# A change to a kernel

A Trainium2 kernel in raw Bass. Each change is traced through the code before it is run; then its result is given, and at the end why.

## The inputs

From the reference program:

~~~python
D_MODEL = 2048
BATCH = 1
SEQ = 256
DEPTH = 2
DEC_BATCH = 8
DEC_SEQ = 8
PAST_LEN = 2048
PAGE_SIZE = 128
N_META = 16
N_EVEN = (DEPTH + 1) // 2
N_ODD = DEPTH // 2
D_A = D_MODEL // 2
H_A = 8
BS_A = D_A // H_A
CONV_A = 4
C_RG = 8.0
D_B = D_MODEL // 2
H_B = 8
DK_B = D_B // H_B
DV_B = D_B // H_B
CHUNK_B = 64
LB_FLOOR = 1e-30
D_C = D_MODEL // 2
GROUP_C = 16
G_C = D_C // GROUP_C
P_C = 64
D_FF = ((8 * D_MODEL // 3 + 127) // 128) * 128
CONV_F = 3
EPS = 1e-6
EVEN_SPLITS = (D_A, D_A, D_B, D_B, D_B, D_B)
EVEN_SPLIT_IDX = tuple(int(v) for v in np.cumsum(EVEN_SPLITS)[:-1])
kernel_name = "hybrid_rglru_hgrn2_s5_convffn_step"
F32 = jnp.float32
~~~

The reference program's inputs, by name, type and shape:

~~~text
x_prompt: float32 [1, 256, 2048]
x_sample: float32 [8, 8, 2048]
state_a_conv: float32 [1, 8, 3, 1024]
state_a_h: float32 [1, 8, 1024]
state_b_S: float32 [1, 8, 8, 128, 128]
state_c_re: float32 [1, 8, 64, 64]
state_c_im: float32 [1, 8, 64, 64]
state_ffn_conv: float32 [2, 8, 2, 5504]
meta_tokens: float32 [16, 2048]
g_mix: float32 [2, 2048]
w_in_e: float32 [1, 2048, 6144]
conv_a_w: float32 [1, 4, 1024]
conv_a_b: float32 [1, 1024]
w_ra: float32 [1, 8, 128, 128]
b_ra: float32 [1, 8, 128]
w_ia: float32 [1, 8, 128, 128]
b_ia: float32 [1, 8, 128]
lam_a: float32 [1, 1024]
lb_logits: float32 [1, 1024]
gn_b: float32 [1, 1024]
w_out_e: float32 [1, 2048, 2048]
w_in_c: float32 [1, 2048, 1024]
lam_re: float32 [1, 64, 64]
lam_im: float32 [1, 64, 64]
log_dt: float32 [1, 64]
bmat_re: float32 [1, 64, 64, 16]
bmat_im: float32 [1, 64, 64, 16]
cmat_re: float32 [1, 64, 16, 64]
cmat_im: float32 [1, 64, 16, 64]
d_skip: float32 [1, 1024]
w_glu_v: float32 [1, 1024, 2048]
w_glu_g: float32 [1, 1024, 2048]
g_ffn: float32 [2, 2048]
w_up: float32 [2, 2048, 5504]
w_gate: float32 [2, 2048, 5504]
conv_f_w: float32 [2, 3, 5504]
conv_f_b: float32 [2, 5504]
w_down: float32 [2, 5504, 2048]
g_final: float32 [2048]
~~~

## The kernel

This version passes the check below. Parts that the changes do not touch are left out, as marked.

~~~python
import numpy as np
import concourse.bass as bass
from concourse import mybir
from contextlib import ExitStack
F32 = mybir.dt.float32
F32R = mybir.dt.float32r
U32 = mybir.dt.uint32
ALU = mybir.AluOpType
ACT = mybir.ActivationFunctionType
ds = bass.ds
P = 128
D = 2048
DC = D // P
META, SEQ = 16, 256
TP = META + SEQ
NS, LS = 8, 8
T = TP + NS * LS
# ... lines 18 to 29 left out
CH = 16
STEP = 4
BLK = 1 + CH + NS
# ... lines 33 to 35 left out
PCH = TP // CH
# ... lines 37 to 61 left out
        self.eng, self.sem, self.base, self.k, self.i, self.per = eng, sem, 0, 0, None, 0
# ... lines 63 to 123 left out
def build(nc, a, o):
    PH, _ = plan()
    ctx = ExitStack()
    with ctx:
        def sb(name, shape, dt=F32):
            return ctx.enter_context(nc.sbuf_tensor(name, shape, dt))
        def sem(name):
            return ctx.enter_context(nc.semaphore(name))
        X = sb("X", [P, DC, T])
        raw = sb("raw", [P, RING, TW])
        wh = sb("wh", [P, RING, TW], F32R)
        wl = sb("wl", [P, RING, TW], F32R)
        prm = sb("prm", [P, PCOLS])
        ident = sb("ident", [P, P])
        ones = sb("ones", [P, P])
        masks = sb("masks", [P, 4])
        rs = sb("rs", [P, T])
        ssq = sb("ssq", [P, T])
        sq = sb("sq", [P, T])
        hlast = sb("hlast", [P, 1 + NS, HEADS])
        ncva = sb("ncva", [P, 1 + NS, 3, HEADS])
        tiny = sb("tiny", [P, 12, HEADS])
        rate, lbm, oml = tiny[:, 0, :], tiny[:, 1, :], tiny[:, 2, :]
        arena = nc.sbuf_base
        arena += -arena % 32
        def place(name, shape, at, dt=F32):
            t = nc.alloc_sbuf_tensor_at(name, shape, dt, offset=arena + at)
            size = 4 * int(np.prod(shape[1:]))
            assert arena + at + size <= nc.sbuf_usable_end, (name, arena + at + size - nc.sbuf_usable_end)
            return t, at + size + (-size % 32)
        act, at_h = place("act", [P, 16, 2, T], 0, F32R)
        h, at_u = place("h", [P, DC, 2, T], at_h, F32R)
        def union(at, *items):
            out = []
            for name, shape in items:
                t, at = place(name, shape, at)
# ... lines 160 to 171 stand in the diff
        UPW = 2 + TP + NS * (2 + LS)
        UP, CV, GT, AC, SF, NCF, srow, orow = union(
            at_u, ("UP", [P, UPW]), ("CV", [P, UPW]), ("GT", [P, T]), ("AC", [P, T]),
            ("SF", [P, NS * 2, FFC]), ("NCF", [P, 1 + NS, 2, FFC]), ("srow", [P, 6, P]), ("orow", [P, 7, P]))
        BT, BX, st5 = union(0, ("BT", [P, 8, STEP, 2, P]), ("BX", [P, 2, 8, P]), ("st5", [P, NS, 2, PAIRS]))
        cq, = union(14 * slot_bytes, ("cq", [P, PAIRS, C5]))
        cp, = union(at_u + 11424, ("cp", [P, PAIRS, C5]))
        m0, m1 = union(0, ("m0", [P, 2, QUARTER * BLK]), ("m1", [P, 2, QUARTER * BLK]))
        SCt, g0, g1 = union(8 * slot_bytes, ("SCt", [P, 2, PAIRS, PCH]), ("g0", [P, 2, 3, 4, PAIRS]), ("g1", [P, 2, 3, 4, PAIRS]))
        ys5, = union(8 * slot_bytes + 4352, ("ys5", [P, YS_RING, T]))
        CT3 = BX.rearrange("p r j n -> p (r j) n").rearrange("p (j r) n -> p j r n", r=2)
        xs, CT4, SC, fin5 = union(at_h, ("xs", [P, 2, PAIRS, XW]), ("CT4", [P, 8, 2, P]), ("SC", [P, PCH, 2, PAIRS]),
                                  ("fin5", [P, 1 + NS, 2, PAIRS]))
        cpq, = union(at_h + 4 * (2 * PAIRS * XW + 16 * P), ("cpq", [P, 2, 2, PAIRS, C5]))
        io5o, = union(4 * 16 * P * STEP, ("io5o", [2 * PAIRS, 9, P]))
        U5, K5 = union(at_u, ("U5", [P, 8, STEP * XW]), ("K5", [P, STEP, 8, 2 * C5]))
        sp5, = union(at_u, ("sp5", [P, SPREAD_RING, 2, QUARTER, 4, CH]))
        sq5, = union(at_u + 4 * 8 * STEP * XW, ("sq5", [P, 2, QUARTER, 3, CH]))
        bp, bq = union(at_u + 4 * 8 * STEP * XW, ("bp", [P, PAIRS, C5]), ("bq", [P, PAIRS, C5]))
        A64 = ncva.rearrange("p s r c -> p (s r c)")[:, 0:3 * PAIRS].rearrange("p (k q) -> p k q", k=3)
        at_f = at_u + 18080
        CT1, CT2, C0, B2, AP5, eye5 = union(
            at_f, ("CT1", [P, 8, 2, P]), ("CT2", [P, 8, 2, P]), ("C0", [P, 2, PAIRS, C5]), ("B2", [P, 2, PAIRS, C5]),
            ("AP5", [P, 3, len(POWERS), PAIRS]), ("eye5", [P, 2 * C5]))
        tw5, = union(at_u + 11424, ("tw5", [P, 2, PAIRS]))
        r5, CN, io5, Bn = union(at_f, ("r5", [PAIRS, 16, P]), ("CN", [P, 2, 8, P5]), ("io5", [2 * PAIRS, NS, P]),
                                ("Bn", [P, 2, PAIRS, C5]))
        CX, = union(at_f, ("CX", [P, 2, 8, P]))
        CTs5 = (CT1, CT2, CT3, CT4)
        GS, VT = union(at_u, ("GS", [P, T]), ("VT", [P, T]))
        yg, yo = union(at_u, ("yg", [P, 2, T]), ("yo", [P, 3, D]))
        wide = [ctx.enter_context(nc.psum_tensor(f"banks{4 * i}", [P, 4, 512], F32)) for i in range(2)]
        bank = [wide[i // 4][:, i % 4, :] for i in range(8)]
        BA = (bank[3], bank[4])
        BM = (bank[5], bank[6])
        BO = bank[7]
        XB = (*bank[1:5], bank[6], bank[0])
        RB = (bank[5], bank[3], bank[4], bank[6])
        TB = bank[4:8]
        landed = [sem(f"landed{s}") for s in range(RING)]
        rounded = sem("rounded")
        split = sem("split")
        used = sem("used")
        evac = sem("evac")
        h_hi, h_lo = sem("h_hi"), sem("h_lo")
        act_hi, act_lo = sem("act_hi"), sem("act_lo")
        ssq_added = sem("ssq_added")
        ms_done = sem("ms_done")
        ms_inv = sem("ms_inv")
        rstd = sem("rstd")
        dchain, pchain = sem("dchain"), sem("pchain")
        consts_in, gains_in, rows_in = sem("consts_in"), sem("gains_in"), sem("rows_in")
        x_in = [sem(f"x_in{g}") for g in range(4)]
        rows_t, rows_c = sem("rows_t"), sem("rows_c")
        x_t, tok_sq, diag_made = sem("x_t"), sem("tok_sq"), sem("diag_made")
        once = sem("once")
        lam_v, lam_a = sem("lam_v"), sem("lam_a")
        out_dma = sem("out_dma")
        sg, sk, gated = sem("sg"), sem("sk"), sem("gated")
        lv_ready, lv_done, lv_taken = sem("lv_ready"), sem("lv_done"), sem("lv_taken")
        ks_end, tvm, masks_made = sem("ks_end"), sem("tvm"), sem("masks_made")
        conv_in, ct, xc, gates, gates_read = sem("conv_in"), sem("ct"), sem("xc"), sem("gates"), sem("gates_read")
# ... lines 234 to 239 stand in the diff
        up_in, cv0, cv2, gelu, prod = sem("up_in"), sem("cv0"), sem("cv2"), sem("gelu"), sem("prod")
        sf_in, sf_t, sf_c = sem("sf_in"), sem("sf_t"), sem("sf_c")
        nc_t, nc_c, nc_v = sem("nc_t"), sem("nc_c"), sem("nc_v")
        in5, a5v, a5a, t5, x5, x5a, x5v, st_in = (sem(n) for n in ("in5", "a5v", "a5a", "t5", "x5", "x5a", "x5v", "st_in"))
        a_made, b2_made, cx_made, c0_made, ap_made, ct_made = (sem(n) for n in ("a_made", "b2_made", "cx_made", "c0_made", "ap_made", "ct_made"))
        ct4_zero, ct4_made = sem("ct4_zero"), sem("ct4_made")
        u5_zero, bx_made, bx_used, bt_t, bt_c, k_spread, k_made = (
            sem(n) for n in ("u5_zero", "bx_made", "bx_used", "bt_t", "bt_c", "k_spread", "k_made"))
        scan5, kconv, quarters, fourth, carried, ends5, spread5, fin_made, fs_t, fs_c, y_made, y5g = (
            sem(n) for n in ("scan5", "kconv", "quarters", "fourth", "carried", "ends5", "spread5", "fin_made", "fs_t", "fs_c", "y_made", "y5g"))
        gsig = sem("gsig")
        yg_done, y_t, y_c = sem("yg_done"), sem("y_t"), sem("y_c")
        block = ctx.enter_context(nc.Block())
        flat = lambda x: x.rearrange("(c p) -> c p", p=P)
        rowsets = [
            [(a["g_mix"].rearrange("l (c p) -> (l c) p", p=P), 32), (a["g_ffn"].rearrange("l (c p) -> (l c) p", p=P), 32),
             (flat(a["g_final"]), 16)],
            *[[(a["conv_f_w"].rearrange("l k (c p) -> (l k c) p", p=P)[86 * q:86 * q + 86], 86)] for q in range(3)],
            [(a["conv_f_b"].rearrange("l (c p) -> (l c) p", p=P), 86)],
            [(a["conv_a_w"][0].rearrange("k (c p) -> (k c) p", p=P), 32), (flat(a["conv_a_b"][0]), 8),
             (a["b_ra"][0], 8), (a["b_ia"][0], 8), (flat(a["lam_a"][0]), 8), (flat(a["lb_logits"][0]), 8),
             (flat(a["gn_b"][0]), 8), (flat(a["d_skip"][0]), 8)],
            [(a["state_a_h"][0].rearrange("s (c p) -> (s c) p", p=P), 64)],
            *[[(a["state_a_conv"][0].rearrange("s r (c p) -> (s r c) p", p=P)[96 * q:96 * q + 96], 96)] for q in range(2)],
        ]
        def x_columns(eng, g):
            xp, xsm = a["x_prompt"][0], a["x_sample"].rearrange("s t d -> (s t) d")
            cols = slice(g * (D // 4), (g + 1) * (D // 4))
            for t, r0, r1, src in ((0, 0, META, a["meta_tokens"]), (0, META, P, xp[0:P - META]), (1, 0, P, xp[P - META:2 * P - META]),
                                   (2, 0, META, xp[2 * P - META:SEQ]), (2, META, META + NS * LS, xsm)):
# ... lines 270 to 278 left out
        def padded(t, start, pitch):
            return t[:, start:start + NS * pitch].rearrange("p (s w) -> p s w", w=pitch)
        def samples(t):
            return t[:, TP:T].rearrange("p (s w) -> p s w", w=LS)
        def decays(h):
            if h == 1:
                return FM[:, 0:T]
            at, n = DECAYS[h]
            return FT[:, at:at + n]
        def level_cols(h):
            return T if h <= 4 else TP if h == 8 else TP - CH
# ... lines 290 to 292 left out
        XAs, CTs = padded(XA, 3 + TP, 3 + LS), padded(CT, 3 + TP, 3 + LS)
        UPs, CVs = padded(UP, 2 + TP, 2 + LS), padded(CV, 2 + TP, 2 + LS)
        NORMS = {"head": 0, "up00": 1, "win": 2, "up10": 3, "final": 4}
        def by_block(t):
            prompt = t[:, 0:TP].rearrange("p (c i e) -> p e i c", i=CH // STEP, e=STEP)
            return prompt[:, :, 1:4, :], prompt[:, :, 0, :], t[:, TP:T].rearrange("p (s b e) -> p e b s", b=LS // STEP, e=STEP)
# ... lines 299 to 327 left out
        def _(e):
            e.dma_start(ident[:], a["c_ident"]).then_inc(consts_in, 16)
# ... lines 330 to 373 left out
        def _(e):
            sc = nc.scalar
            def round_tile(ph, i, j):
                e.wait_ge(landed[j % RING], (ph.slot_use(i, j) + 1) * 16)
                e.wait_ge(used, ph.tile(i, j) + 1 + RING)
                sc.activation(wh[:, j % RING, :], raw[:, j % RING, :], ACT.Copy).then_inc(rounded, 1)
            def hi_of_x(ph, i, r, g, c):
                e.wait_ge(evac, ph.group(i, r) + 1 + BANK_CREDIT)
                sc.activation(part(h, c, 0), one(X, c), ACT.Copy, scale=prm[:, ds(c + g, 1)]).then_inc(h_hi, 1)
# ... lines 383 to 390 left out
            def row_columns(q):
                w = (80, 86, 86, 86, 86, 88, 64, 96, 96)[q]
                c0 = (0, 80, 166, 252, 338, 424, 512, 576, 672)[q]
                e.wait_ge(rows_t, q + 1)
                sc.activation(prm[:, c0:c0 + w], RB[q % 4][:, 0:w], ACT.Copy).then_inc(rows_c, 1)
            def round_first(j):
                e.wait_ge(landed[j], 16)
                sc.activation(wh[:, j, :], raw[:, j, :], ACT.Copy).then_inc(rounded, 1)
            row_columns(0)
            e.wait_ge(rows_c, 1)
            for g in range(4):
                for c in range(4 * g, 4 * g + 4):
                    e.wait_ge(x_t, c + 1)
                    sc.activation(h[:, c, 0, :], XB[c % 6][:, 0:T], ACT.Copy, scale=col("g_mix", c)).then_inc(h_hi, 1)
# ... lines 405 to 422 left out
            def head(i, ended):
                n = i + 1
                for j in range(12):
                    round_tile(ph, i, j)
                    if ended:
                        end_of(i - 1, j)
                    if ended and j == 0:
                        output_taken(i - 1)
                    if j == 1:
                        e.wait_ge(evac, ph.group(i, 0) + 1 + BANK_CREDIT)
                        sc.activation(FM[:], FZ[:], ACT.Sigmoid).then_inc(sg, 1)
                        sc.activation(K[:, 0:T], FZ[:], ACT.Sigmoid, scale=-1.0).then_inc(sk, 1)
                    if j == 7:
                        e.wait_ge(conv_in, n)
                        sc.activation(CT[:, 0:360], XA[:, 3:363], ACT.Identity, scale=dcol("conv_a_w", i, 24),
                                      bias=dcol("conv_a_b", i)).then_inc(ct, 1)
                    if j == 8:
                        e.wait_ge(vt, n)
                        sc.activation(TV[:, 0:2, :], BO[:, 0:256].rearrange("p (a n) -> p a n", a=2), ACT.Copy)
                        sc.activation(TV[0:80, 2, :], BO[0:80, 256:384], ACT.Copy).then_inc(tv_copied, 1)
                    if j == 9:
                        e.wait_ge(evac, ph.group(i, 4) + 1 + BANK_CREDIT)
                        sc.activation(SB[:], GB[:], ACT.Sigmoid).then_inc(sbg, 1)
                    if j == 10:
                        e.wait_ge(gates, n)
                        sc.activation(RT[:], BM[0][:, 0:T], ACT.Sigmoid, bias=dcol("b_ra", i))
                        sc.activation(IG[:], BM[1][:, 0:T], ACT.Sigmoid, bias=dcol("b_ia", i)).then_inc(gates_read, 1)
                        e.wait_ge(gates_read, n)
                        sc.activation(AA[:], RT[:], ACT.Exp, scale=tiny[:, 0, ds(i, 1)]).then_inc(aa, 1)
                        sc.activation(CT[:, 0:T], RT[:], ACT.Tanh, scale=tiny[:, 0, ds(i, 1)]).then_inc(th, 1)
# ... lines 453 to 458 stand in the diff
                sc.activation(W[:], BO[:, 0:T], ACT.Square).then_inc(oo, 1)
            def end_of(i, j):
                n = i + 1
                if j == 0:
                    e.wait_ge(kt, n)
                    sc.activation(TK[:, 0:2, :], BM[0][:, 0:256].rearrange("p (a n) -> p a n", a=2), ACT.Copy)
                    sc.activation(TK[0:80, 2, :], BM[0][0:80, 256:384], ACT.Copy).then_inc(tk_copied, 1)
                    e.wait_ge(evac, ph.group(i, 5) + 1 + BANK_CREDIT)
                    sc.activation(GA[:], GA[:], ACT.Gelu_apprx_tanh).then_inc(ga, 1)
                if j == 1:
                    e.wait_ge(u_ready, i * 3 + 3)
                    e.wait_ge(s_out, i * 32 + 16)
                    sc.activation(SR[:], BA[0][:, 0:P], ACT.Copy).then_inc(sr_copied, 1)
                if j == 2:
                    e.wait_ge(oa, n)
                    sc.activation(part(act, i * 2, 0), HH[:], ACT.Copy).then_inc(act_hi, 1)
                if j == 5:
                    e.wait_ge(oinv, n)
                    sc.activation(SB[:], SB[:], ACT.Sqrt).then_inc(osq, 1)
                if j == 6:
                    e.wait_ge(ob, n)
                    sc.activation(part(act, i * 2 + 1, 0), OB[:], ACT.Copy).then_inc(act_hi, 1)
                    e.wait_ge(s_done, n * NS + NS)
                    e.wait_ge(sr_copied, n)
                    e.dma_start(o["p_b_S"][0, 0, ds(i, 1)].rearrange("a k v -> k (a v)"), SR[:]).then_inc(s_out, 16)
                    e.dma_start(o["s_b_S"][0, :, ds(i, 1)].rearrange("s a k v -> k s (a v)"), SS[:]).then_inc(s_out, 16)
            head(0, False)
            with e.Fori(1, HEADS) as i:
# ... lines 487 to 506 left out
            def past_copied(l, qs):
                for q in qs:
                    w = min(P, 688 - q * P)
                    e.wait_ge(sf_t, l * 6 + q + 1)
                    sc.activation(SF.rearrange("p a f -> p (a f)")[:, q * P:q * P + w], TB[q % 4][:, 0:w], ACT.Copy).then_inc(sf_c, 1)
            def last_copied(l, qs):
                for q in qs:
                    w = min(P, 774 - q * P)
                    e.wait_ge(nc_t, 3 + l * 7 + q + 1)
                    sc.activation(orow[0:w, q, :], TB[q % 4][0:w, 0:P], ACT.Copy).then_inc(nc_c, 1)
            with e.Fori(2, 4) as i:
                wout(i)
            for q in range(3):
                w = (P, 216 - P, 72)[q]
                e.wait_ge(nc_t, q + 1)
                sc.activation(orow[0:w, q, :], TB[q][0:w, 0:P], ACT.Copy).then_inc(nc_c, 1)
# ... lines 523 to 533 left out
            def ffn(l, gnext):
                for p, (f0, n) in enumerate(PARTS):
                    ph = PH[f"up{l}{p}"]
                    cc = l * FFC + f0
                    def up(i, first=False):
                        for j in range(4):
# ... lines 540 to 550 left out
                            if j == 3:
                                e.wait_ge(prod, i + (cc + 1))
                                sc.activation(part(act, i, 0), AC[:], ACT.Copy).then_inc(act_hi, 1)
# ... lines 554 to 586 left out
            def poles(b, j):
# ... lines 588 to 597 left out
                if (b, j) == (4, 0):
                    e.wait_ge(t5, 2)
                    for r in range(2):
                        for hb in range(2):
                            for g in range(2):
                                rowsl = slice(g * P5, (g + 1) * P5)
                                src = bank[3 + 2 * r + hb][rowsl].rearrange("p (q g c) -> p q g c", g=2, c=C5)[:, :, g, :]
                                sc.activation(C0[rowsl, r, 16 * hb:16 * hb + 16, :], src, ACT.Copy)
                    e.wait_ge(t5, 3)
                    sc.activation(st5.rearrange("p s r k -> p (s r k)"), bank[2], ACT.Copy).then_inc(c0_made, 1)
# ... lines 608 to 612 left out
            for i in range(4):
                for j in range(4):
# ... lines 615 to 617 left out
                    if (i, j) in BX_COPIED:
                        k = BX_COPIED.index((i, j))
                        for b in range(4):
                            r, hb = b // 2, b % 2
                            e.wait_ge(bt_t, 4 * k + b + 1)
                            sc.activation(BT[:, 4 * hb:4 * hb + 4, k, r, :], bank[2 + b].rearrange("p (j n) -> p j n", j=4),
                                          ACT.Copy).then_inc(bt_c, 1)
            e.wait_ge(bx_used, STEP)
            for g in range(2):
                ins = sc.activation(K5.rearrange("p k j n -> p (k j) n")[:, :, g * C5:(g + 1) * C5],
                                    bank[6].rearrange("p (m c) -> p m c", c=C5), ACT.Copy, scale=masks[:, g:g + 1])
            ins.then_inc(k_spread, 1)
            for j in range(8):
                e.wait_ge(x5, j + 1)
                take_x(lambda to, x: sc.activation(to, x, ACT.Copy), j).then_inc(x5a, 1)
            e.wait_ge(scan5, 4)
            sc.activation(fin5[:, 1:1 + NS].rearrange("p s r q -> p r q s"), xs[:, :, :, XW - NS:XW], ACT.Copy)
            e.wait_ge(quarters, 1)
            sc.activation(SCt[:, :, :, 0:PCH:4], SC[:, 0:PCH:4].rearrange("p c r q -> p r q c"), ACT.Copy).then_inc(fourth, 1)
            sc.activation(fin5[:, 0], SC[:, PCH - 1], ACT.Copy).then_inc(fin_made, 1)
# ... lines 638 to 640 left out
            def ends(u):
                q = slice(u * QUARTER, (u + 1) * QUARTER)
                sc.activation(sp5[:, u % SPREAD_RING, :, :, 3, :], SCt[:, :, q, 0:CH], ACT.Copy).then_inc(ends5, 1)
            for u in range(SPREAD_RING):
                ends(u)
            for k in range(8):
# ... lines 647 to 655 left out
                sc.activation(act[:, k, 0, :], ys, ACT.Copy).then_inc(act_hi, 1)
# ... lines 657 to 668 left out
            for s in range(9):
                e.wait_ge(fs_t, s + 1)
                sc.activation(io5o[:, s, :], BM[s % 2][0:2 * PAIRS, 0:P], ACT.Copy).then_inc(fs_c, 1)
# ... lines 672 to 684 left out
            for c in range(DC):
                e.wait_ge(y_t, c + 1)
                sc.activation(yo[:, 0:2, c * P:(c + 1) * P], bank[c % 2][:, 0:256].rearrange("p (a n) -> p a n", a=2), ACT.Copy)
                sc.activation(yo[0:64, 2, c * P:(c + 1) * P], bank[c % 2][0:64, 256:384], ACT.Copy).then_inc(y_c, 1)
                if c % 4 == 3:
                    c0, c1 = (c - 3) * P, (c + 1) * P
                    e.wait_ge(y_c, c + 1)
                    e.dma_start(o["y_prompt"][0, 0:P, c0:c1], yo[:, 0, c0:c1]).then_inc(out_dma, 16)
                    e.dma_start(o["y_prompt"][0, P:2 * P, c0:c1], yo[:, 1, c0:c1]).then_inc(out_dma, 16)
                    e.dma_start(o["y_sample"].rearrange("s t d -> (s t) d")[:, c0:c1], yo[0:64, 2, c0:c1]).then_inc(out_dma, 16)
# ... lines 695 to 697 left out
        def _(e):
# ... lines 699 to 705 left out
            with e.Fori(0, HEADS) as i:
                n = i + 1
                e.dma_start(WR[:, 0, :], a["w_ra"][0, ds(i, 1)].rearrange("a k n -> k (a n)")).then_inc(wr_in, 16)
                e.dma_start(WR[:, 1, :], a["w_ia"][0, ds(i, 1)].rearrange("a k n -> k (a n)")).then_inc(wr_in, 16)
# ... lines 710 to 716 left out
                gp.tensor_tensor(QF[:], Q[:], FM[:], ALU.mult).then_inc(lv_ready, 1)
                for s in range(1, NLV - 1):
# ... lines 719 to 721 left out
                    if h < 128:
                        q, k = halves_of(QF[:, 0:cols], h, 1), halves_of(K[:, 0:cols], h, 0)
                        gp.tensor_tensor(q, q, by(0), ALU.mult).then_inc(lv_ready, 1)
                        gp.tensor_tensor(k, k, by(1), ALU.mult).then_inc(lv_ready, 1)
                    else:
                        gp.tensor_tensor(K[:, 0:P], K[:, 0:P], decays(h)[:, 1:2].to_broadcast([P, P]), ALU.mult).then_inc(lv_ready, 1)
                    if s == 5:
                        e.wait_ge(s_done, i * NS + NS)
                        e.wait_ge(s_out, i * 32 + 16)
                        f = decays(8)[:, 2 * PCH:2 * PCH + NS]
                        ends = st.mark(gp.tensor_tensor(FE[:], f, ones[:, 0:NS], ALU.mult))
                        e.dma_start(SS[:], a["state_b_S"][0, :, ds(i, 1)].rearrange("s a k v -> k s (a v)")).then_inc(ss_in, 16)
                e.wait_ge(lv_done, i * NLV + NLV)
                e.wait_ge(lv_ready, i * LVR + LVR)
                gp.tensor_tensor(K[:, 0:TP - CH], K[:, 0:TP - CH], decays(CH)[:, PCH - 1:PCH].to_broadcast([P, TP - CH]), ALU.mult)                     .then_inc(ks_end, 1)
                st.need(ends)
                e.wait_ge(tv_copied, n)
                gp.tensor_tensor(TVM[0:80], TV[0:80, 2:3, :].to_broadcast([80, NS // 2, P]),
                                 M4[0:80].unsqueeze(2).to_broadcast([80, NS // 2, P]), ALU.mult).then_inc(tvm, 1)
                e.wait_ge(gates_read, n)
                st.then(gp.tensor_tensor(IG[:], IG[:], XC[:], ALU.mult))
                e.wait_ge(mu, n)
                gp.tensor_tensor(IG[:, 1:T], IG[:, 1:T], RT[:, 1:T], ALU.mult).then_inc(b_ready, 1)
# ... lines 745 to 836 left out
        def _(e):
# ... lines 838 to 842 left out
                    .then_inc(split, 1)
            def multiplied(ph, i, j):
                e.wait_ge(used, ph.tile(i, j) + 1 + CREDIT)
            def lo_of_x(c, g, hn):
                e.wait_ge(h_hi, hn)
                hi = part(h, c, 0).bitcast(F32)
                v.scalar_tensor_tensor(out=part(h, c, 1), in0=one(X, c), scalar=prm[:, ds(c + g, 1)], in1=hi,
                                       op0=ALU.mult, op1=ALU.subtract).then_inc(h_lo, 1)
            def norm_inverse(n):
                e.wait_ge(ms_done, n + 1)
                st.then(v.tensor_scalar(rs[:], BO[:, 0:T], 1.0 / D, EPS, ALU.mult, ALU.add))
                v.reciprocal(rs[:], rs[:]).then_inc(ms_inv, 1)
                e.wait_ge(rstd, n + 1)
            v.memset(tiny[:, 11, 0:1], 0.0).then_inc(split, CREDIT)
            v.memset(tiny[:, 11, 1:2], 0.0).then_inc(used, CREDIT)
            v.memset(tiny[:, 11, 2:3], 0.0).then_inc(evac, BANK_CREDIT)
            v.memset(tiny[:, 11, 3:4], 0.0).then_inc(inter, 1)
            v.memset(tiny[:, 11, 4:5], 0.0).then_inc(s_done, NS)
            v.memset(tiny[:, 11, 5:6], 0.0).then_inc(s_out, 16)
            v.memset(ones[:], 1.0)
            v.memset(AT[:], 0.0)
            e.wait_ge(consts_in, 16)
            for w in EM_AT:
                n = P // (2 * w)
                at = EM_AT[w]
                st.then(v.tensor_reduce(EM[:, at:at + n], halves_of(ident[:], w, 0), mybir.AxisListType.X, ALU.add))
                v.tensor_copy(EM[:, at + n:at + 2 * n], EM[:, at:at + n])
# ... lines 870 to 875 stand in the diff
            ins.then_inc(masks_made, 1)
            def split_first(j):
                e.wait_ge(rounded, j + 1)
                v.tensor_tensor(wl[:, j, :], raw[:, j, :], wh[:, j, :].bitcast(F32), ALU.subtract).then_inc(split, 1)
            for c in range(DC):
                e.wait_ge(h_hi, c + 1)
                v.tensor_copy(X[:, c, :], XB[c % 6][:, 0:T])
                v.scalar_tensor_tensor(out=h[:, c, 1, :], in0=XB[c % 6][:, 0:T], scalar=col("g_mix", c),
                                       in1=h[:, c, 0, :].bitcast(F32), op0=ALU.mult, op1=ALU.subtract).then_inc(h_lo, 1)
                if c in (11, 14):
                    split_first((c - 11) // 3)
            e.wait_ge(tok_sq, 4)
            v.tensor_reduce(tss[:, 0:2], tsq[:, 0:2, :], mybir.AxisListType.X, ALU.add)
            st.then(v.tensor_reduce(tss[0:80, 2:3], tsq[0:80, 2:3, :], mybir.AxisListType.X, ALU.add))
            for t, n in enumerate((P, P, T - 2 * P)):
                ins = v.tensor_scalar(DG[0:n, t, 0:n], ident[0:n, 0:n], tss[0:n, t:t + 1], None, ALU.mult)
            ins.then_inc(diag_made, 1)
            v.memset(XA[:, 0:3], 0.0)
            v.memset(K[:, T:3 * P], 0.0).then_inc(once, 1)
            for j in (2, 3):
                split_first(j)
            norm_inverse(0)
            lam = prm[:, COL["lam_a"]:COL["lam_a"] + HEADS]
            lb = prm[:, COL["lb"]:COL["lb"] + HEADS]
            e.wait_ge(rows_c, 9)
            st.then(v.scalar_tensor_tensor(out=tiny[:, 3, :], in0=lam, scalar=-1.0, in1=lam, op0=ALU.mult, op1=ALU.max))
            v.tensor_tensor(tiny[:, 5, :], lb, lb, ALU.subtract).then_inc(lam_v, 1)
# ... lines 903 to 929 left out
            def head(i, ended):
                n = i + 1
                def level(s):
# ... lines 933 to 936 left out
                    if h < P:
                        v.memset(EM[:, 331 + s:332 + s], 0.0)
                    if h == 0:
                        v.copy_predicated(AT[:, 0:2 * P].rearrange("p (a n) -> p a n", a=2),
                                          ident[:].bitcast(U32).unsqueeze(1).to_broadcast([P, 2, P]),
                                          src[:, 0:2 * P].rearrange("p (a n) -> p a n", a=2)).then_inc(lv_taken, 1)
                        ins = v.copy_predicated(AT[0:80, 2 * P:T], ident[0:80, 0:80].bitcast(U32), src[0:80, 2 * P:T])
                    elif h < P:
                        cols = level_cols(h)
                        nb = cols // (2 * h)
                        ins = v.copy_predicated(halves_of(AT[:, 0:cols], h, 1),
                                                EM[:, EM_AT[h]:EM_AT[h] + nb].bitcast(U32).unsqueeze(2).to_broadcast([P, nb, h]),
                                                src[:, 0:cols // 2].rearrange("p (b w) -> p b w", w=h))
                    elif h == P:
                        ins = v.tensor_copy(AX[:, 0:P], src[:, 0:P])
                    else:
                        ins = v.tensor_copy(AX[:, P:P + 2 * CH], src[:, 0:2 * CH])
                    ins.then_inc(lv_taken, 1)
                for j in range(12):
                    if ended and j == 0:
                        end_of(i - 1, -1)
                    if j == 2:
                        e.wait_ge(sk, n)
                        st.then(v.tensor_scalar(FM[:], FM[:], tiny[:, 2, ds(i, 1)], tiny[:, 1, ds(i, 1)], ALU.mult, ALU.add))
                        v.tensor_scalar(K[:, 0:T], K[:, 0:T], tiny[:, 2, ds(i, 1)], None, ALU.mult).then_inc(gated, 1)
# ... lines 962 to 968 left out
                    if j == 1:
                        take(i, FZ[:], 0)
                    if j == 3:
                        take(i, Q[:], 1)
                        if not ended:
                            decay_rates()
                    if j == 5:
                        take(i, V[:], 2)
                    if j == 7:
                        multiplied(ph, i, 7)
                        pv = bank[ph.bank(3)][:, 0:T]
                        v.tensor_tensor(XA[:, 3:3 + TP], pv[:, 0:TP], rs[:, 0:TP], ALU.mult)
                        v.tensor_tensor(XAs[:, :, 3:3 + LS], samples(pv), samples(rs), ALU.mult).then_inc(evac, 1)
# ... lines 982 to 984 left out
                        v.tensor_copy(ncva[:, 0, :, ds(i, 1)].rearrange("p r c -> p (r c)"), XA[:, TP:TP + 3])
                        v.tensor_copy(ncva[:, 1:1 + NS, :, ds(i, 1)].rearrange("p s r c -> p s (r c)"), XAs[:, :, LS:LS + 3])
                        e.wait_ge(ct, n)
                        for k in (2, 1):
                            st.then(v.scalar_tensor_tensor(out=CT[:, 0:360], in0=XA[:, k:k + 360], scalar=dcol("conv_a_w", i, 8 * k),
                                                           in1=CT[:, 0:360], op0=ALU.mult, op1=ALU.add))
                        v.scalar_tensor_tensor(out=XC[:, 0:TP], in0=XA[:, 0:TP], scalar=dcol("conv_a_w", i), in1=CT[:, 0:TP],
                                               op0=ALU.mult, op1=ALU.add)
                        v.scalar_tensor_tensor(out=samples(XC), in0=XAs[:, :, 0:LS], scalar=dcol("conv_a_w", i),
                                               in1=CTs[:, :, 0:LS], op0=ALU.mult, op1=ALU.add).then_inc(xc, 1)
                    if j == 9:
                        take(i, GB[:], 4)
                    if j == 9:
                        e.wait_ge(sbg, n)
                        st.then(v.scalar_tensor_tensor(out=GB[:], in0=GB[:], scalar=dcol("gn_b", i), in1=SB[:],
                                                       op0=ALU.mult, op1=ALU.mult))
                    if j == 10:
                        e.wait_ge(th, n)
                        st.then(v.tensor_tensor(RT[:], AA[:], AA[:], ALU.mult))
                        v.scalar_tensor_tensor(out=RT[:], in0=RT[:], scalar=1.0, in1=CT[:, 0:T], op0=ALU.add, op1=ALU.mult) \
                            .then_inc(t_in, 1)
            def chain(i):
                e.wait_ge(u_ready, 3 * i + 3)
                e.wait_ge(inter, i + 2)
                for u in range(NS):
                    kv, at = (BM[0], u) if u < 2 else (BM[1], u - 2) if u < 6 else (BO, u - 6)
                    v.scalar_tensor_tensor(out=SS[:, u, :], in0=SS[:, u, :], scalar=FE[:, u:u + 1],
                                           in1=kv[:, at * P:(at + 1) * P], op0=ALU.mult, op1=ALU.add) \
                        .then_inc(s_done, 1)
            def end_of(i, j):
                n = i + 1
                if j == -1:
                    take(i, GA[:], 5)
                if j == 1:
                    e.wait_ge(b_ready, n)
                    h0 = prm[:, COL["a_h"]:COL["a_h"] + 64].rearrange("p (s c) -> p s c", c=HEADS)[:, :, ds(i, 1)].rearrange("p s c -> p (s c)")
                    st.then(v.tensor_tensor(HH[:, 0:NS], AA[:, TP:T:LS], h0, ALU.mult))
                    st.then(v.tensor_tensor(IG[:, TP:T:LS], IG[:, TP:T:LS], HH[:, 0:NS], ALU.add))
                    st.then(v.memset(AA[:, TP:T:LS], 0.0))
                    st.then(v.tensor_tensor_scan(HH[:], AA[:], IG[:], 0.0, ALU.mult, ALU.add))
                    v.tensor_copy(hlast[:, 0, ds(i, 1)], HH[:, TP - 1:TP])
                    st.then(v.tensor_copy(hlast[:, 1:1 + NS, ds(i, 1)].rearrange("p s c -> p (s c)"), HH[:, TP + LS - 1:T:LS]))
                    e.wait_ge(ga, n)
                    v.tensor_tensor(HH[:], HH[:], GA[:], ALU.mult).then_inc(oa, 1)
                if j == 2:
                    chain(i)
                if j == 3:
                    e.wait_ge(act_hi, i * 2 + 1)
                    v.tensor_tensor(part(act, i * 2, 1), HH[:], part(act, i * 2, 0).bitcast(F32), ALU.subtract).then_inc(act_lo, 1)
                if j == 5:
                    e.wait_ge(oms, n)
                    st.then(v.tensor_scalar(SB[:], BO[:, 0:T], 1.0 / P, EPS, ALU.mult, ALU.add))
                    v.reciprocal(SB[:], SB[:]).then_inc(oinv, 1)
                if j == 6:
                    e.wait_ge(osq, n)
                    st.then(v.tensor_tensor(OB[:], OB[:], SB[:], ALU.mult))
                    v.tensor_tensor(OB[:], OB[:], GB[:], ALU.mult).then_inc(ob, 1)
                    e.wait_ge(act_hi, i * 2 + 2)
                    v.tensor_tensor(part(act, i * 2 + 1, 1), OB[:], part(act, i * 2 + 1, 0).bitcast(F32), ALU.subtract).then_inc(act_lo, 1)
# ... lines 1044 to 1071 left out
            def poles(b, j):
# ... lines 1073 to 1114 left out
                if (b, j) == (2, 3):
# ... lines 1116 to 1130 left out
                    v.tensor_reduce(eye5[:], ident[:].rearrange("p (q c) -> p c q", q=4), mybir.AxisListType.X, ALU.add) \
                        .then_inc(cx_made, 1)
            def ffn(l, gnext, norm_next):
                for p, (f0, n) in enumerate(PARTS):
# ... lines 1135 to 1138 left out
                    def up(i, first=False):
                        for j in range(4):
# ... lines 1141 to 1148 left out
                            if j == 1:
                                multiplied(ph, i, 1)
                                pv = bank[0][:, 0:T]
                                v.tensor_tensor(UP[:, 2:2 + TP], pv[:, 0:TP], rs[:, 0:TP], ALU.mult)
                                v.tensor_tensor(UPs[:, :, 2:2 + LS], samples(pv), samples(rs), ALU.mult).then_inc(evac, 1)
# ... lines 1154 to 1156 left out
                                v.tensor_copy(NCF[:, 0, :, ds(i + f0, 1)].rearrange("p r f -> p (r f)"), UP[:, TP:TP + 2])
                                v.tensor_copy(NCF[:, 1:1 + NS, :, ds(i + f0, 1)].rearrange("p s r f -> p s (r f)"), UPs[:, :, LS:LS + 2])
# ... lines 1159 to 1163 left out
                            if j == 3:
# ... lines 1165 to 1168 left out
                                v.tensor_tensor(AC[:, 0:TP], GT[:, 0:TP], CV[:, 0:TP], ALU.mult)
                                v.tensor_tensor(samples(AC), samples(GT), CVs[:, :, 0:LS], ALU.mult).then_inc(prod, 1)
# ... lines 1171 to 1233 left out
            def scan_quarter(u):
                q = slice(u * QUARTER, (u + 1) * QUARTER)
                e.wait_ge(x5a, 2 * u + 2)
                for i in range(1, 4):
                    n = PCH if i == 1 else PCH + NS
# ... lines 1239 to 1266 left out
            enters = lambda r: SC[:, 0:CH:4, r, :].unsqueeze(1).to_broadcast(full)
# ... lines 1268 to 1281 left out
            def spread(u):
# ... lines 1283 to 1285 left out
                full = [P, QUARTER, 3, CH]
                S = lambda r: SCt[:, r, q, 0:CH].unsqueeze(2).to_broadcast(full)
# ... lines 1288 to 1325 left out
        def _(e):
# ... lines 1327 to 1347 left out
            def mean_squares(n):
                e.wait_ge(ssq_added, n * DC)
                pe.matmul(BO[:, 0:T], ones[:], ssq[:], start=True, stop=True).then_inc(ms_done, 1)
            def token_mean_squares():
                e.wait_ge(diag_made, 1)
                e.wait_ge(masks_made, 1)
                for t, n in enumerate((P, P, T - 2 * P)):
                    ins = pe.matmul(BO[:, t * P:t * P + n], ones[0:n, :], DG[0:n, t, 0:n], start=True, stop=True)
                ins.then_inc(ms_done, 1)
            def rows_turned(q):
                w = (80, 86, 86, 86, 86, 88, 64, 96, 96)[q]
                pe.transpose(RB[q % 4][:, 0:w], rows[0:w, q, :], ident[0:w, 0:w]).then_inc(rows_t, 1)
# ... lines 1360 to 1362 left out
            for c in range(DC):
# ... lines 1364 to 1367 left out
                for t in range(3):
                    n = (P, P, T - 2 * P)[t]
                    ins = pe.transpose(XB[c % 6][:, t * P:t * P + n], xin[0:n, t, c * P:(c + 1) * P], ident[0:n, 0:n])
                ins.then_inc(x_t, 1)
            ph = ph_head = PH["head"]
            def level(i, s):
# ... lines 1374 to 1381 left out
                key = lambda k: K[:, k * P:(k + 1) * P]
                if h == 0:
                    for k, w in enumerate((P, P, T - 2 * P)):
                        ins = pe.matmul(out[:, k * P:k * P + w], key(k), Q[:, k * P:k * P + w], start=True, stop=True)
                elif h < P:
                    for k in range(3 if h <= 8 else 2):
                        w = min(P, level_cols(h) - k * P)
                        ins = pe.matmul(out[:, k * P // 2:(k * P + w) // 2].rearrange("p (b w) -> p b w", w=h), key(k),
                                        halves_of(QF[:, k * P:k * P + w], h, 1), start=True, stop=True)
                elif h == P:
                    ins = pe.matmul(out[:, 0:P], key(0), QF[:, P:2 * P], start=True, stop=True)
                else:
                    for k in range(2):
                        ins = pe.matmul(out[:, k * CH:(k + 1) * CH], key(k), QF[:, 2 * P:TP], start=True, stop=True)
                ins.then_inc(lv_done, 1)
            def head(i, ended):
                n = i + 1
                for j in range(12):
                    if j % 2 == 0:
                        free(ph, i, j // 2)
                    if not ended and j == 0:
                        e.wait_ge(h_lo, DC - 4)
                    if not ended and j == 1:
                        token_mean_squares()
                        e.wait_ge(h_lo, DC)
                    half = None
                    if j in LV_HALF:
                        half = lambda: level(i, LV_HALF[j])
                    elif j == 0 and ended:
                        half = lambda: keys_turned(i - 1)
                    tile(ph, i, j, 8, from_h(8 * (j % 2)), ph.bank(j // 2), j % 2 == 0, j % 2 == 1, half)
                    if not ended and j == 1:
                        e.wait_ge(rows_in, 16 * 16)
                        for q in range(1, 9):
                            if q >= 5:
                                e.wait_ge(rows_c, q - 3)
# ... lines 1418 to 1423 stand in the diff
                        if ended:
                            e.wait_ge(oinv, i)
                        e.wait_ge(evac, ph.group(i, 2) + 1 + BANK_CREDIT)
                        for k in range(3):
                            w = min(P, T - k * P)
                            ins = pe.transpose(BO[0:w, k * P:(k + 1) * P], V[:, k * P:k * P + w], ident[:])
                        ins.then_inc(vt, 1)
                    if j == 9:
                        e.wait_ge(xc, n)
# ... lines 1433 to 1438 stand in the diff
                for k in range(3):
                    w = min(P, T - k * P)
                    ins = pe.transpose(BM[0][0:w, k * P:(k + 1) * P], K[:, k * P:k * P + w], ident[:])
                ins.then_inc(kt, 1)
            def end_of(i, j):
                n = i + 1
# ... lines 1445 to 1460 stand in the diff
                    e.wait_ge(tvm, n)
                    e.wait_ge(oo, n)
                    if isinstance(i, int):
                        e.wait_ge(oinv, n)
                    for k, rn in enumerate((P, P, CH)):
                        pe.matmul(BA[0][:, 0:P], TK[0:rn, k, :], TV[0:rn, k, :], start=k == 0, stop=k == 2)
                    for out, r0, rn, m0, mn in ((BM[0], 0, 32, 0, 2), (BM[1], 32, 32, 0, 4), (BO, 64, 16, 2, 2)):
                        ins = pe.matmul(out[:, 0:mn * P], TK[r0:r0 + rn, 2, :],
                                        TVM[r0:r0 + rn, m0:m0 + mn, :].rearrange("p m v -> p (m v)"), start=True, stop=True)
                        ins.then_inc(u_ready, 1)
                if j == 3:
                    e.wait_ge(sr_copied, n)
                if j == 5:
                    e.wait_ge(oo, n)
                    if not isinstance(i, int):
                        e.wait_ge(s_done, n * NS + NS)
                    pe.matmul(BO[:, 0:T], ones[:], W[:], start=True, stop=True).then_inc(oms, 1)
            head(0, False)
            with e.Fori(1, HEADS) as i:
                head(i, True)
            def mixed(half):
                return lambda k: (act[:, 2 * k + half, 0, :], act[:, 2 * k + half, 1, :])
            ph = PH["wout"]
            e.wait_ge(evac, ph.group(0, 0) + BANK_CREDIT)
            for t in range(8):
                half = None
                if t == 0:
                    half = lambda: keys_turned(HEADS - 1)
# ... lines 1489 to 1501 left out
            def past_turned(l, qs):
                for q in qs:
# ... lines 1504 to 1506 left out
                    pe.transpose(TB[q % 4][:, 0:w], srow[0:w, q, :], ident[0:w, 0:w]).then_inc(sf_t, 1)
            def last_turned(l, qs):
                flat = NCF.rearrange("p s r f -> p (s r f)")
                for q in qs:
# ... lines 1511 to 1513 left out
                    pe.transpose(TB[q % 4][0:w, 0:P], flat[:, q * P:q * P + w], ident[:]).then_inc(nc_t, 1)
# ... lines 1515 to 1517 left out
            for q, src in enumerate((flatn[:, 0:P], flatn[:, P:216], hlast.rearrange("p s c -> p (s c)"))):
                pe.transpose(TB[q][0:src.shape[1], 0:P], src, ident[:]).then_inc(nc_t, 1)
# ... lines 1520 to 1527 left out
            def poles(b, j):
                if (b, j) == (2, 1):
                    e.wait_ge(a5v, 4)
                    for k, r in enumerate((12, 13, 8, 9)):
                        ins = pe.transpose(bank[2][:, k * PAIRS:(k + 1) * PAIRS], r5[:, r, :], ident[0:PAIRS, 0:PAIRS])
                    ins.then_inc(t5, 1)
                if (b, j) == (3, 3):
                    e.wait_ge(cx_made, 1)
                    for r in range(2):
                        for m in range(8):
                            ins = pe.transpose(bank[3 + 2 * r + m // 4][:, m % 4 * P:(m % 4 + 1) * P], CX[:, r, m, :], ident[:])
# ... lines 1539 to 1541 left out
                    for s in range(NS):
                        ins = pe.transpose(bank[2][:, s * 64:(s + 1) * 64], io5[:, s, :], ident[0:64, 0:64])
                    ins.then_inc(t5, 1)
            def tables(k):
# ... lines 1546 to 1548 left out
                for b in range(4):
                    for m in range(4):
                        ins = pe.transpose(bank[2 + b][:, m * P:(m + 1) * P], BX[:, b // 2, 4 * (b % 2) + m, :], ident[:])
# ... lines 1552 to 1673 left out
            for s in range(9):
                if s >= 2:
                    e.wait_ge(fs_c, s - 1)
                pe.transpose(BM[s % 2][0:2 * PAIRS, 0:P], fin5[:, s].rearrange("p r q -> p (r q)"), ident[:]).then_inc(fs_t, 1)
# ... lines 1678 to 1686 left out
            for c in range(DC):
# ... lines 1688 to 1690 left out
                for t, (t0, n) in enumerate(((META, P), (META + P, P), (TP, NS * LS))):
                    ins = pe.transpose(bank[c % 2][0:n, t * P:(t + 1) * P], yg[:, c % 2, t0:t0 + n], ident[:])
# ... lines 1693 to 1697 left out
_OUTS = [("y_prompt", (1, SEQ, D)), ("y_sample", (NS, LS, D))] + [
    (f"{w}_{n}", shape(b)) for w, b in (("p", 1), ("s", NS)) for n, shape in (
# ... lines 1700 to 1716 left out
~~~

## The check

Each version is built for the chip and then run in the instruction-level simulator with its race detector on. The run must end, and the outputs must be finite and agree with the reference within bounds. A version can fail by a data race, a semaphore race, a deadlock, NaN or inf, wrong values, a read of memory that it has not written, or a refusal by the build. The simulator fills memory that was never written with NaN and refuses most reads of bytes that still belong to an earlier tile.

## Change 1, to the kernel above

~~~diff
--- before.py
+++ after.py
@@ -160,12 +160,12 @@
                 out.append(t)
             return out
         xin, rows = union(at_u, ("xin", [P, 3, D]), ("rows", [P, 9, P]))
-        (XA, CT, IG, AA, HH, GA, Q, FZ, V, GB, SB, K, FM, QF, W, OB, TK, TV, TVM, WR, SS, SR, FE, FT, AT, AX, EM, M4) = union(
+        (XA, CT, IG, AA, HH, GA, Q, FZ, V, GB, SB, K, FM, QF, W, OB, TK, TV, TVM, WR, SS, SR, FE, FT, AT, AX, EM, M4, SEL, OT) = union(
             at_u, ("XA", [P, 363]), ("CT", [P, 363]), ("IG", [P, T]), ("AA", [P, T]), ("HH", [P, T]), ("GA", [P, T]),
             ("Q", [P, T]), ("FZ", [P, T]), ("V", [P, T]), ("GB", [P, T]), ("SB", [P, T]), ("K", [P, 3 * P]),
             ("FM", [P, T]), ("QF", [P, T]), ("W", [P, T]), ("OB", [P, T]), ("TK", [P, 3, P]), ("TV", [P, 3, P]),
             ("TVM", [P, NS // 2, P]), ("WR", [P, 2, P]), ("SS", [P, NS, P]), ("SR", [P, P]), ("FE", [P, NS]),
-            ("FT", [P, 368]), ("AT", [P, T]), ("AX", [P, P + 2 * CH]), ("EM", [P, 339]), ("M4", [P, NS // 2]))
+            ("FT", [P, 368]), ("AT", [P, T]), ("AX", [P, P + 2 * CH]), ("EM", [P, 339]), ("M4", [P, NS // 2]), ("SEL", [P, 4 * LS]), ("OT", [P, 2, P]))
         slot_bytes = 2 * T * 4
         sqj, tsq, tss, DG = union(0, ("sqj", [P, 3, 4, D // 4]), ("tsq", [P, 3, 4]), ("tss", [P, 4]), ("DG", [P, 3, P]))
         XC, RT = union(14 * slot_bytes, ("XC", [P, T]), ("RT", [P, T]))
@@ -234,6 +234,7 @@
         aa, th, t_in, mu, b_ready, ga, oa = sem("aa"), sem("th"), sem("t_in"), sem("mu"), sem("b_ready"), sem("ga"), sem("oa")
         kt, tk_copied = sem("kt"), sem("tk_copied")
         vt, tv_copied, sr_copied = sem("vt"), sem("tv_copied"), sem("sr_copied")
+        past_read, past_copied_out = sem("past_read"), sem("past_copied_out")
         u_ready, s_done, inter = sem("u_ready"), sem("s_done"), sem("inter")
         sbg, oo, oms, oinv, osq, ob = sem("sbg"), sem("oo"), sem("oms"), sem("oinv"), sem("osq"), sem("ob")
         wr_in, ss_in, s_out = sem("wr_in"), sem("ss_in"), sem("s_out")
@@ -453,6 +454,8 @@
                     if j == 11:
                         e.wait_ge(t_in, n)
                         sc.activation(RT[:], RT[:], ACT.Sqrt, scale=-1.0).then_inc(mu, 1)
+                        e.wait_ge(past_read, n)
+                        sc.activation(OT.rearrange("p r v -> p (r v)"), BO[:, 0:2 * P], ACT.Copy).then_inc(past_copied_out, 1)
             def output_taken(i):
                 e.wait_ge(inter, i + 2)
                 sc.activation(OB[:], BO[:, 0:T], ACT.Copy)
@@ -870,6 +873,8 @@
                 if w <= 8:
                     n3 = 40 // w if w < 8 else 1
                     v.tensor_copy(EM[:, at + 2 * n:at + 2 * n + n3], EM[:, at:at + n3])
+            for j in range(4):
+                v.tensor_copy(SEL[:, j * LS:(j + 1) * LS], ident[:, 40 * j:40 * j + LS])
             for r0, u0 in ((0, 0), (32, 2), (64, 4)):
                 own = ident[r0:r0 + 32, CH + u0 * LS:CH + (u0 + 4) * LS].rearrange("p (m w) -> p m w", w=LS)
                 ins = v.tensor_reduce(M4[r0:r0 + 32], own, mybir.AxisListType.X, ALU.add)
@@ -1418,6 +1423,8 @@
                             rows_turned(q)
                     if j in LV_END:
                         level(i, LV_END[j])
+                    if j == 10:
+                        past_states(i)
                     if ended:
                         end_of(i - 1, j)
                     if j == 7:
@@ -1433,6 +1440,15 @@
                         e.wait_ge(wr_in, n * 32)
                         pe.matmul(BM[0][:, 0:T], WR[:, 0, :], XC[:], start=True, stop=True)
                         pe.matmul(BM[1][:, 0:T], WR[:, 1, :], XC[:], start=True, stop=True).then_inc(gates, 1)
+            def past_states(i):
+                e.wait_ge(tv_copied, i + 1)
+                e.wait_ge(ss_in, (i + 1) * 16)
+                for r in range(2):
+                    for q in range(4):
+                        c0 = TP + r * 4 * LS
+                        ins = pe.matmul(BO[32 * q:32 * q + 32, r * P:(r + 1) * P], QF[:, c0:c0 + 4 * LS], SS[:, 4 * r + q, :],
+                                        start=True, stop=True)
+                ins.then_inc(past_read, 1)
             def keys_turned(i):
                 e.wait_ge(ks_end, i + 1)
                 e.wait_ge(gates_read, i + 1)
@@ -1445,16 +1461,16 @@
                 if j == 0:
                     e.wait_ge(lv_taken, n * LVT)
                     e.wait_ge(tv_copied, n)
-                    e.wait_ge(ss_in, n * 16)
+                    e.wait_ge(past_copied_out, n)
                     pe.matmul(BO[:, 0:P], TV[:, 0, :], AT[:, 0:P], start=True, stop=True)
                     pe.matmul(BO[:, P:2 * P], TV[:, 0, :], AX[:, 0:P], start=True, stop=False)
                     pe.matmul(BO[:, P:2 * P], TV[:, 1, :], AT[:, P:2 * P], start=False, stop=True)
                     pe.matmul(BO[:, 2 * P:T], TV[0:80, 2, :], AT[0:80, 2 * P:T], start=True, stop=False)
                     for k in range(2):
                         pe.matmul(BO[:, 2 * P:TP], TV[:, k, :], AX[:, P + k * CH:P + (k + 1) * CH], start=False, stop=False)
-                    for u in range(NS):
-                        c0 = TP + u * LS
-                        ins = pe.matmul(BO[:, c0:c0 + LS], SS[:, u, :], QF[:, c0:c0 + LS], start=False, stop=u == NS - 1)
+                    for r in range(2):
+                        c0 = TP + r * 4 * LS
+                        ins = pe.matmul(BO[:, c0:c0 + 4 * LS], OT[:, r, :], SEL[:], start=False, stop=r == 1)
                     ins.then_inc(inter, 1)
                 if j == 1:
                     e.wait_ge(tk_copied, n)
~~~

### Trace

1. The diff, in order.
   - `union`: adds `SEL` [P, 32] and `OT` [P, 2, P] behind `M4`.
   - Semaphores: adds `past_read` and `past_copied_out`.
   - ACT, `j == 11`: waits `past_read`, copies `BO[:, 0:2 * P]` to `OT`, increments `past_copied_out`.
   - DVE setup: four copies from `ident` into `SEL`.
   - PE `head`, `j == 10`: calls `past_states(i)` after any `LV_END` level and before `end_of(i - 1, 10)`.
   - PE `past_states`: eight matmuls, `QF` by `SS`, into `BO` (bank 7), partitions 32q, columns r*128.
   - PE `end_of`, `j == 0`: the `ss_in` wait becomes a `past_copied_out` wait; eight `SS` matmuls become two `OT` by `SEL` matmuls.

2. Is the algebra the same? For r = 0, q = 2, stationary `QF[:, 272:304]` is [128, 32] and moving `SS[:, 2, :]` is [128, 128], so partitions 64..95 receive all 32 tokens against state 2. Only tokens 16..23, at partitions 80..87, belong to that state. `SEL[:, j * LS:(j + 1) * LS]` takes `ident[:, 40 * j:40 * j + LS]`; j = 2 gives 80..87. j = 0 gives 0..7, and j = 3 gives 120..127, the last columns of `ident`. The second product, `OT[:, r, :]` transposed by `SEL`, is [v, 32], at 272 for r = 0 and 304 for r = 1, ending at 336 = T. Column 16 + w takes token 16 + w with state 2, as the removed loop did. The selected weights are 1.0, so nothing is lost in scale.

3. Are shapes and placement legal? Both operands span 128 partitions, the output is 32 partitions by 128 fp32, and the start is 0, 32, 64 or 96. The Trainium skill's TensorE page takes the column tile from the output's start partition and admits 96. `QF` and `SS` are plain F32 in SBUF. The M = 32 outputs lie in one bank. Different column tiles may use one bank at once under the PSUM page; all eight matmuls have K = 128, so no different row tiles meet. The one residue is a builder check on start 96, a start that no printed matmul uses; no printed line refuses it.

4. Does each `start=True` destroy an earlier result? r = 1 clears the bank's written bits in quadrants that hold r = 0 data. The PSUM page says only bits are cleared, not data, and none of these products accumulates. The ACT copy therefore reads all 128 partitions of 256 written columns. `OT` is completely written, so no NaN multiplies a zero of `SEL`.

5. Does the final accumulation keep its group? `BO[:, 2 * P:T]` opens with `start=True` on columns 256..335, then two AX products, then 272..303 and 304..335 with `start=False`. Bits are set there, so both add. `stop` falls on r == 1, and `inter` is attached to that last matmul.

6. Do the new buffers overlap something live? From `at_u`: XA and CT end at 2944, nine T rows at 15040, K at 16576, four more at 21952, TK 23488, TV 25024, TVM 27072, WR 28096, SS 32192, SR 32704, FE 32736, FT 34208, AT 35552, AX 36192, EM 37568, M4 37600. `SEL` is 37600..37728 and `OT` 37728..38752. `xin` and `rows` end at 24576 + 4608 = 29184, below both, so setup DMAs do not cover `SEL`.
   Later, `at_f` = 18080 plus CT1 and CT2 (16384) puts `C0` at 34464. With C5 = 16, since `eye5` of 2 * C5 comes from 128/4, and PAIRS = 32, C0 and B2 are 4096 each and B2 ends at 42656. The old union therefore already reached beyond 38752, so space holds. `Bn` (34464..38560) now crosses `SEL` and `OT` as well as AT and AX. AT is read by PE in the same block that increments `inter`; PE completes matmuls in program order, so a wait on that block's end covers the new reads. The DMA waits themselves are left out.

7. Who writes `SEL` before the first read? DVE does, after `consts_in`, ahead of the `M4` reduces whose last raises `masks_made`. PE waits `masks_made` in `token_mean_squares` at head 0, j = 1. The first `SEL` read is head 1, j = 0. DVE is strict FIFO, which places the copies before the instruction carrying the increment.

8. Is `BO` free at `past_states`? In head i >= 1, BO carries end_of(i-1, 0), then at j = 1 the `u_ready` product after `oo`, then at j = 5 `oms` after `s_done`, then at j = 7 the V transposes after `oinv`, and ACT's two copies at j = 8 with `tv_copied`. `past_states` waits `tv_copied` i + 1. For head 0 the token mean squares precede the j = 7 transposes, which wait on `evac` of group 2. The next writer is end_of(i, 0), waiting `past_copied_out` n. Between them only `keys_turned`, in BM, and levels run. Printed `BA` and `BM` uses do not touch bank 7; the lines choosing a level's `out` are left out.

9. Is `SS` ready, and held long enough? PE waits `ss_in` (i + 1) * 16: 16 for head 0, 64 for head 3, 128 for head 7, one DMA of 16 each. Full count means landed data. DVE's `chain(i)` overwrites `SS` only after `inter` i + 2; with the initial credit of 1 that is end_of(i, 0), behind the reads. The next load waits `s_done`, behind that chain. Removing `ss_in` from `end_of` leaves it covered, since PE already waited in `past_states`.

10. Is `QF[:, 272:336]` final by j = 10? `level_cols` returns T only for h <= 4; at h == 8 it is TP = 272. Later Pool writes do not touch the sample columns. Levels go through `LV_HALF[j]` and `LV_END[j]`, at most two per j, so at most two remain for j = 11. The Pool loop `range(1, NLV - 1)` with h from 1 to 128 by doubling makes NLV about 10, so in ascending order level 7 precedes `past_states`. Level 7 needs the earlier multiplies; its wait is in the omitted lines.

11. Can moving `ss_in` forward close a cycle? Pool issues the SS DMA at s == 5 after `s_done` i * 8 + 8 and `s_out` i * 32 + 16. Head 0 has credits 8 and 16. Head 3 needs `s_done` 32 and `s_out` 112: chain(2) at DVE j = 2 and ACT DMAs at j = 6, both before PE j = 10. Pool needs levels up to about 5, which by step 10 precede the wait. No printed Pool wait before s == 5 needs `past_read` or ACT j = 11.

12. Does ACT block PE? ACT runs `round_tile(ph, i, 11)` and the Sqrt first, then waits `past_read` n. PE needs rounding of tile 10 for j = 10, issued earlier. `t_in` comes from DVE after `th`, which ACT issued at j = 10. After `past_read`, ACT copies and proceeds to tile 12. PE's j = 11 tile already has its rounding. No cycle appears, and head 7's copy serves end_of(7, 0) inside `wout`.

13. Can `OT` be overwritten while read? The ACT write in head i waits `past_read` i + 1, raised by PE after end_of(i - 1, 0) at j = 0, and PE completes in order. Each new semaphore has one increment per head and a wait of n.

14. Forecast: nothing found fails. The riskiest access is the `SS`/`QF` read at j = 10 into shared `BO`; `e.wait_ge(tv_copied, i + 1)`, `e.wait_ge(ss_in, (i + 1) * 16)` and `e.wait_ge(past_copied_out, n)` close it. Remaining doubts are the unseen level schedule and a build check on start partition 96. A pass is expected.

Verdict before the run: it passes the check (chance of passing: 80 in 100).

### Result

The version passed the check. It also gave the right result on a Trainium2 chip.

## Why change 1 passed

A near version failed with a data race:

~~~text
PsumBankConflict: PSUM bank conflict (core 0): PE WRITE(banks4) and the earlier Activation READ(banks4) both use PSUM bank 7, partitions 0-31, and nothing orders them: the earlier instruction is Activation instruction #76 and engine PE is only synchronized with Activation instructions through #71.
Prior Instruction I-1046 : ACT Activation wait:S[past_read]>=1 out=[dt.float32@OT_82_set:[[256, 128], [1, 256]]] in=[dt.float32@banks4_set+1536:[[2048, 128], [1, 256]], 0, 1, 0] func=ActivationFunctionType.Copy  update:S[past_copied_out]++1
[cut]
~~~

From that version to this one:

~~~diff
--- before.py
+++ after.py
@@ -1462,4 +1462,5 @@
                     e.wait_ge(lv_taken, n * LVT)
                     e.wait_ge(tv_copied, n)
+                    e.wait_ge(past_copied_out, n)
                     pe.matmul(BO[:, 0:P], TV[:, 0, :], AT[:, 0:P], start=True, stop=True)
                     pe.matmul(BO[:, P:2 * P], TV[:, 0, :], AX[:, 0:P], start=True, stop=False)
@@ -1468,5 +1469,4 @@
                     for k in range(2):
                         pe.matmul(BO[:, 2 * P:TP], TV[:, k, :], AX[:, P + k * CH:P + (k + 1) * CH], start=False, stop=False)
-                    e.wait_ge(past_copied_out, n)
                     for r in range(2):
                         c0 = TP + r * 4 * LS
~~~

The easiest place to break was bank 7, which `past_states` fills, ACT empties into `OT`, and `end_of(i, 0)` fills again. The line that keeps it right is `e.wait_ge(past_copied_out, n)`, placed before `pe.matmul(BO[:, 0:P], TV[:, 0, :], AT[:, 0:P], start=True, stop=True)`.

The near version had the same wait, but below the `AX` matmuls and just above the `OT` products. There it protected the bytes of `OT`, yet the first PE writes to `BO` were free to run while ACT still read `BO[:, 0:2 * P]`. The message says this: a PE write and the earlier Activation read I-1046, with `wait:S[past_read]>=1` and output `OT`, share bank 7, partitions 0-31, and PE is synchronized only through Activation #71, short of #76. The PE instruction is not named; likely it is the first matmul into `BO[:, 0:P]`.

The rule comes from the message and the Trainium skill's PSUM page: two engines on one bank and quadrant must be ordered, whichever columns they touch.

The `SS` reads are guarded by `e.wait_ge(ss_in, (i + 1) * 16)` and, for the slot's next use, by `inter`; the waits that guard the `QF` reads stand in left-out lines.

The trace in hindsight. The forecast was right. Step 8 decided it: it names `past_copied_out` as the wait before the next writer of `BO`, which is what the near version lacked there.

Step 12 is false in "proceeds to tile 12": `for j in range(12)` ends at 11, so ACT goes on to the next head's j = 0, or past the loop after head 7. The absence of a cycle is unaffected. Step 8 is false in "only `keys_turned`, in BM, and levels run": the `tile` matmuls of j = 11 and of the next j = 0 run there, in banks whose lines are left out, and no level does.

The level order in step 10, the omitted `out` of `level` in step 8, the reuse of the arena in step 6 and "inside `wout`" in step 12 rested on left-out lines or a guess.

The pass settles step 14's doubt over start partition 96 and, for this run, the unseen level order.

To carry over. When a PSUM bank is drained into SBUF between two groups of matmuls, check that the wait on the drain stands before the first later write to that bank, and not only before the first read of the SBUF copy.
